# A change to a kernel

A Trainium2 kernel in Tile. Each change is traced through the code before it is run; then its result is given, and at the end why.

## The inputs

From the reference program:

~~~python
D_MODEL = 1024
BATCH = 1
SEQ = 1024
DEPTH = 1
CTX_LEN = 256
GRID_W = 64
LRU_WIDTH = 512
LRU_HEADS = 8
LRU_HEAD_DIM = LRU_WIDTH // LRU_HEADS
LRU_CONV_W = 4
LRU_CONV_LEFT = 2
LRU_C = 8.0
MLA_HEADS = 8
QK_NOPE_DIM = 64
QK_ROPE_DIM = 32
QK_HEAD_DIM = QK_NOPE_DIM + QK_ROPE_DIM
V_HEAD_DIM = 64
Q_LORA_RANK = 256
KV_LORA_RANK = 128
MLA_WIDTH = MLA_HEADS * V_HEAD_DIM
MLA_SCALE = QK_HEAD_DIM ** -0.5
ROPE_PAIRS_PER_AXIS = QK_ROPE_DIM // 4
ROPE_BASE = 10000.0
Q_BLOCK = 128
MIX_WIDTH = LRU_WIDTH + MLA_WIDTH
OFF_GATE = LRU_WIDTH
OFF_CQ = 2 * LRU_WIDTH
OFF_CKV = OFF_CQ + Q_LORA_RANK
OFF_KR = OFF_CKV + KV_LORA_RANK
IN_PROJ_WIDTH = OFF_KR + QK_ROPE_DIM
D_FF = 2816
FFN_CONV_W = 3
FFN_CONV_LEFT = 1
N_MOD = 6
NORM_EPS = 1e-6
kernel_name = "hybrid_rglru_mla_convffn_dit_layer"
~~~

The reference program's inputs, by name, type and shape:

~~~text
x: float32 [1, 1024, 1024]
c: float32 [1, 1024]
ctx: float32 [1, 256, 1024]
c_ctx: float32 [1024]
w_mod: float32 [1, 1024, 6144]
b_mod: float32 [1, 6144]
g_pre_mix: float32 [1, 1024]
g_post_mix: float32 [1, 1024]
g_pre_ffn: float32 [1, 1024]
g_post_ffn: float32 [1, 1024]
w_in: float32 [1, 1024, 1440]
lru_conv_w: float32 [1, 4, 512]
lru_conv_b: float32 [1, 512]
lru_w_a: float32 [1, 2, 8, 64, 64]
lru_b_a: float32 [1, 2, 512]
lru_w_x: float32 [1, 2, 8, 64, 64]
lru_b_x: float32 [1, 2, 512]
lru_lambda: float32 [1, 2, 512]
mla_g_q: float32 [1, 256]
mla_w_uq: float32 [1, 256, 768]
mla_g_kv: float32 [1, 128]
mla_w_ukv: float32 [1, 128, 1024]
w_out: float32 [1, 1024, 1024]
ffn_w_up: float32 [1, 1024, 5632]
ffn_conv_w: float32 [1, 3, 5632]
ffn_conv_b: float32 [1, 5632]
ffn_w_down: float32 [1, 2816, 1024]
~~~

## The kernel

This version passes the check below. Parts that the changes do not touch are left out, as marked.

~~~python
from contextlib import ExitStack
import concourse.bass as bass
import concourse.tile as tile
from concourse import mybir
from concourse._compat import with_exitstack
F32 = mybir.dt.float32
F32R = mybir.dt.float32r
AF = mybir.ActivationFunctionType
ALU = mybir.AluOpType
AX = mybir.AxisListType
PSUM = bass.MemoryType.PSUM
D = 1024
SEQ = 1024
# ... lines 14 to 19 left out
TOKW = 416
# ... lines 21 to 28 left out
def hybrid_layer_kernel(ctx: ExitStack, tc: tile.TileContext, A, out, dump=None):
    nc = tc.nc
    V, S, G, T = nc.vector, nc.scalar, nc.gpsimd, nc.tensor
    cst = ctx.enter_context(tc.tile_pool(name="cst", bufs=1))
    sp_ = ctx.enter_context(tc.tile_pool(name="sp", bufs=4))
    lp = ctx.enter_context(tc.tile_pool(name="lp", bufs=30))
    wp = ctx.enter_context(tc.tile_pool(name="wp", bufs=5))
    rp_ctx = ExitStack()
    rp = rp_ctx.enter_context(tc.tile_pool(name="rp", bufs=12, reuse_waits="tile"))
    cnt = [0]
    def L(dt=F32, shape=(128, 1024)):
        cnt[0] += 1
        return lp.tile(list(shape), dt, tag="L", name=f"l{cnt[0]}")
    def W(dt=F32, shape=(128, 1024)):
        cnt[0] += 1
        return wp.tile(list(shape), dt, tag="W", name=f"w{cnt[0]}")
    def R(dt=F32, shape=(128, 1280)):
        cnt[0] += 1
        return rp.tile(list(shape), dt, tag="R", name=f"r{cnt[0]}")
    def C(shape, dt=F32):
        cnt[0] += 1
        return cst.tile(list(shape), dt, name=f"c{cnt[0]}")
    def f(ap):
        return ap.bitcast(F32)
    def copy(e, o, i):
        if e == "a":
            S.activation(o, i, AF.Copy)
        elif e == "v":
            V.tensor_copy(o, i)
        else:
            G.tensor_scalar(out=o, in0=i, scalar1=1.0, scalar2=1.0, op0=ALU.mult, op1=ALU.mult)
    def lo(e, o, src, hi):
        (V if e == "v" else G).tensor_tensor(o, src, f(hi), ALU.subtract)
# ... lines 62 to 68 stand in the diff
    nc.sync.dma_start(out=ident, in_=A["ident"])
    ropet = C([128, 2, 8, 32])
    nc.sync.dma_start(out=ropet, in_=A["rope"].rearrange("p (c t d) -> p c t d", c=2, t=8))
    ones = C([128, 128])
    V.memset(ones, 1.0)
    def P(name, i=0, n=None):
        o, w = _OFF[name]
        n = w - i if n is None else n
        return pk[:, o + i:o + i + n]
    def rstd_of(dst, ss, n, inv):
        cnt[0] += 1
        vt = sp_.tile([128, 2, 10], F32, tag="rs", name=f"rs{cnt[0]}")
        v, t = vt[:, 0, 0:n], vt[:, 1, 0:n]
        V.tensor_scalar(out=v, in0=ss, scalar1=inv, scalar2=EPS, op0=ALU.mult, op1=ALU.add)
        S.activation(t, v, AF.Sqrt)
        V.reciprocal(out=dst, in_=t)
        V.tensor_tensor(t, dst, dst, ALU.mult)
        V.scalar_tensor_tensor(out=t, in0=t, scalar=-0.5, in1=v, op0=ALU.mult, op1=ALU.mult)
        V.scalar_tensor_tensor(out=dst, in0=t, scalar=1.5, in1=dst, op0=ALU.add, op1=ALU.mult)
    sil = C([128, 16])
# ... lines 89 to 98 left out
    def load_x(i):
        t = xt[i] = W()
        src = A["ctx"][i * 128:(i + 1) * 128, :] if i < 2 else A["x"][(i - 2) * 128:(i - 1) * 128, :]
        nc.sync.dma_start(out=t, in_=src)
    pe_ctx = ExitStack()
    ps0 = pe_ctx.enter_context(tc.tile_pool(name="ps0", bufs=1, space=PSUM, reuse_waits="tile"))
    def mod_raw(b, kp):
        col = (1024 if b < 2 else 0) + (b % 2) * 512
        raw = L(F32, (128, 2, 512))
# ... lines 108 to 115 left out
    def h_stats(g):
        for i in (2 * g, 2 * g + 1):
            junk = W()
            S.activation(junk, xt[i], AF.Square, accum_out=ss[:, i:i + 1])
        sl = slice(2 * g, 2 * g + 2)
        rstd_of(rs[:, sl], ss[:, sl], 2, 1.0 / D)
        for i in (2 * g, 2 * g + 1):
            V.tensor_scalar(out=xt[i], in0=xt[i], scalar1=rs[:, i:i + 1], scalar2=None, op0=ALU.mult)
    def h_tr(g):
        px = px_of[g] = ps0.tile([128, 8, 256], F32, tag="px", name=f"px{g}", bufs=1)
# ... lines 126 to 128 left out
    def h_mod(g):
        px = px_of[g]
        s = 1 if g == 0 else 0
        for kq in range(2):
            if g == 0:
                hhi["c", kq], hlo["c", kq] = L(F32R, (128, 4, 256)), L(F32R, (128, 4, 256))
            else:
                half = (g - 1) // 2
# ... lines 137 to 139 left out
            tmp = L(F32, (128, 4, 256))
# ... lines 141 to 157 left out
    def load_tok(i):
        t = L(F32, (128, 2, TOKW))
        nc.sync.dma_start(out=t, in_=A["w_tok"][:, i * 2 * TOKW:(i + 1) * 2 * TOKW].rearrange("p (k n) -> p k n", k=2))
        wtr.append(t)
    def split_tok(i):
        h_, l_ = R(F32R, (128, 2, TOKW)), R(F32R, (128, 2, TOKW))
        split(wtr[i], h_, l_, "g", "v")
        wt_hi.append(h_)
        wt_lo.append(l_)
    def mod_out(b, mm):
        rows = L(F32, (128, 512))
        S.activation(rows, mm, AF.Copy)
        pt = ps0.tile([128, 4, 128], F32, tag="po", name=f"mt{b}", bufs=2)
        for m in range(4):
            T.transpose(pt[:, m, :], rows[:, m * 128:(m + 1) * 128], ident)
        tlo = C([128, 4, 2])
        V.tensor_copy(tlo, pt[:, :, 2:4])
        V.tensor_tensor(modv[:, b // 2, (b % 2) * 4:(b % 2) * 4 + 4, :], pt[:, :, 0:2], tlo, ALU.add)
    order = [(b, kp) for b in range(4) for kp in range(4)]
    AHEAD = 6
    pend = {q: mod_raw(*q) for q in order[:AHEAD]}
    late = None
    for n, (b, kp) in enumerate(order):
        if kp == 0:
            mm = ps0.tile([128, 512], F32, tag="mm", name=f"mm{b}", bufs=2)
        raw = pend.pop((b, kp))
        hi, lw = L(F32R, (128, 2, 512)), L(F32R, (128, 2, 512))
        split(raw, hi, lw, "a", "v")
        for j in range(2):
            k = kp * 2 + j
            T.matmul(mm, cs[:, k, :], hi[:, j, :], start=(k == 0), stop=False)
            T.matmul(mm, cs[:, k, :], lw[:, j, :], start=False, stop=(k == 7))
# ... lines 190 to 204 stand in the diff
        if kp == 3:
            late = (b, mm)
    mod_out(*late)
    a1 = C([128, 8, 2])
    s1 = C([128, 8, 2])
    bsc = P("bmod", 0, 8)[:, :, None].to_broadcast([128, 8, 2])
    bsh = P("bmod", 8, 8)[:, :, None].to_broadcast([128, 8, 2])
    gpm = P("gpm")[:, :, None].to_broadcast([128, 8, 2])
# ... lines 213 to 225 stand in the diff
        for k in range(8):
            a_hi, a_lo = h_rng(hhi, k, t0, 128), h_rng(hlo, k, t0, 128)
            b_hi, b_lo = wt_hi[k // 2][:, k % 2, :], wt_lo[k // 2][:, k % 2, :]
            T.matmul(po, a_hi, b_hi, start=(k == 0), stop=False)
            T.matmul(po, a_hi, b_lo, start=False, stop=False)
            T.matmul(po, a_lo, b_hi, start=False, stop=(k == 7))
        if i % 2 == 0:
# ... lines 233 to 244 stand in the diff
        def load(k):
# ... lines 246 to 255 stand in the diff
                acc[0] = r
                (G if e == "g" else V).tensor_scalar(out=r, in0=r, scalar1=c, scalar2=1.0, op0=ALU.mult, op1=ALU.mult)
            elif e == "g":
                G.tensor_scalar(out=r, in0=r, scalar1=c, scalar2=1.0, op0=ALU.mult, op1=ALU.mult)
                G.tensor_tensor(acc[0], acc[0], r, ALU.add)
            else:
                V.scalar_tensor_tensor(out=acc[0], in0=r, scalar=c, in1=acc[0], op0=ALU.mult, op1=ALU.add)
        def end():
# ... lines 264 to 271 stand in the diff
                T.matmul(po, ones, acc[0][:, cols], start=True, stop=True)
                if n < 2:
                    x = acc[0][:, cols].rearrange("p (k n) -> p k n", k=4)
# ... lines 275 to 291 stand in the diff
            load_x(2 * g + 4)
            load_x(2 * g + 5)
            h_stats(g + 2)
        if g < 4:
            h_tr(g + 1)
# ... lines 297 to 307 stand in the diff
    CH3 = ((0, 512), (512, 512), (1024, 256))
    def load_w(src):
        t = W()
        nc.sync.dma_start(out=t, in_=src)
        return t
    def prep_w(raw, eh, el):
        hi, lw = W(F32R), W(F32R)
        split(raw, hi, lw, eh, el)
        return hi, lw
    def proj(w, chunks, name):
        hi, lw = w
        po = ps1.tile([128, 1536], F32, tag="big", name=name, bufs=2)
        for k in range(8):
            wh, wl = hi[:, k * 128:(k + 1) * 128], lw[:, k * 128:(k + 1) * 128]
            for t0, n in chunks:
                T.matmul(po[:, t0:t0 + n], wh, h_rng(hhi, k, t0, n), start=(k == 0), stop=False)
            for t0, n in chunks:
                T.matmul(po[:, t0:t0 + n], wh, h_rng(hlo, k, t0, n), start=False, stop=False)
            for t0, n in chunks:
                T.matmul(po[:, t0:t0 + n], wl, h_rng(hhi, k, t0, n), start=False, stop=(k == 7))
        return po
    nl, sp, z, z2, q = (C([128, 8]) for _ in range(5))
    V.tensor_scalar(out=nl, in0=P("lam"), scalar1=-1.0, scalar2=None, op0=ALU.mult)
    V.tensor_tensor(z, nl, P("lam"), ALU.max)
    S.activation(z, z, AF.Exp, scale=-1.0)
    V.tensor_scalar(out=sp, in0=z, scalar1=2.0, scalar2=None, op0=ALU.add)
    V.reciprocal(out=sp, in_=sp)
    V.tensor_tensor(z, z, sp, ALU.mult)
    V.tensor_tensor(z2, z, z, ALU.mult)
    V.tensor_scalar(out=q, in0=z2, scalar1=1.0 / 15, scalar2=None, op0=ALU.mult)
    for d in (13, 11, 9, 7, 5, 3):
        V.scalar_tensor_tensor(out=q, in0=q, scalar=1.0 / d, in1=z2, op0=ALU.add, op1=ALU.mult)
    V.scalar_tensor_tensor(out=q, in0=q, scalar=1.0, in1=z, op0=ALU.add, op1=ALU.mult)
    V.tensor_scalar(out=nl, in0=nl, scalar1=0.0, scalar2=None, op0=ALU.max)
    V.scalar_tensor_tensor(out=sp, in0=q, scalar=2.0, in1=nl, op0=ALU.mult, op1=ALU.add)
    n8, n16, p8 = (C([128, 8]) for _ in range(3))
    V.tensor_scalar(out=n8, in0=sp, scalar1=-8.0, scalar2=None, op0=ALU.mult)
    V.tensor_scalar(out=n16, in0=sp, scalar1=-16.0, scalar2=None, op0=ALU.mult)
    V.tensor_scalar(out=p8, in0=sp, scalar1=8.0, scalar2=None, op0=ALU.mult)
    wg = {}
    def load_wg(m):
        raw = L(F32, (128, 4, 128))
        nc.sync.dma_start(out=raw, in_=A["wg"][:, m * 512:(m + 1) * 512].rearrange("p (i n) -> p i n", i=4))
        t = L(F32R, (128, 2, 4, 128))
        split(raw, t[:, 0], t[:, 1], "g", "g")
        wg[m] = t
    SEG = ((0, SEQ), (SEQ, CTX))
    xc, xch, xcl = {}, {}, {}
    def conv(m, po):
        xr = R()
        S.activation(xr, po[:, 0:NTOK], AF.Copy)
        x = xc[m] = R()
        cw = [P("cw", m * 4 + k, 1) for k in range(4)]
        G.tensor_scalar(out=x, in0=xr, scalar1=cw[2], scalar2=P("cb", m, 1), op0=ALU.mult, op1=ALU.add)
        for o, n in SEG:
            for k, d in ((0, -2), (1, -1), (3, 1)):
                a, b = (o - d, o + n) if d < 0 else (o, o + n - d)
                V.scalar_tensor_tensor(out=x[:, a:b], in0=xr[:, a + d:b + d], scalar=cw[k], in1=x[:, a:b],
                                       op0=ALU.mult, op1=ALU.add)
        xch[m], xcl[m] = R(F32R), R(F32R)
        split(x, xch[m], xcl[m], "g", "v")
    def gate(m, d, g):
        wh, wl = wg[m][:, 0, d * 2 + g, :], wg[m][:, 1, d * 2 + g, :]
        po = ps1.tile([128, 1536], F32, tag="big", name=f"pg{m}{d}{g}", bufs=2)
        for a, n in CH3:
            T.matmul(po[:, a:a + n], wh, xch[m][:, a:a + n], start=True, stop=False)
        for a, n in CH3:
            T.matmul(po[:, a:a + n], wh, xcl[m][:, a:a + n], start=False, stop=False)
        for a, n in CH3:
            T.matmul(po[:, a:a + n], wl, xch[m][:, a:a + n], start=False, stop=True)
# ... lines 378 to 387 stand in the diff
        au = []
        for d in range(2):
            r, i = ri[d]
            c = slice(d * 4 + m, d * 4 + m + 1)
            a, a2 = R(), R()
            S.activation(a, r, AF.Exp, scale=n8[:, c])
            S.activation(a2, r, AF.Exp, scale=n16[:, c])
            S.activation(r, r, AF.Tanh, scale=p8[:, c])
            G.tensor_tensor(i, i, xc[m], ALU.mult)
            V.scalar_tensor_tensor(out=a2, in0=a2, scalar=1.0, in1=r, op0=ALU.add, op1=ALU.mult)
            au.append((a, a2, i, r))
        return au
    def scans(m, au):
        for a, a2, i, h in au:
            S.activation(a2, a2, AF.Sqrt)
        hs = []
        for d in range(2):
            a, a2, i, h = au[d]
            V.tensor_tensor(i, a2, i, ALU.mult)
            if d == 0:
                V.tensor_tensor_scan(out=h[:, SEQ:], data0=a[:, SEQ:], data1=i[:, SEQ:], initial=0.0, op0=ALU.mult, op1=ALU.add)
                V.tensor_tensor_scan(out=h[:, :SEQ], data0=a[:, :SEQ], data1=i[:, :SEQ], initial=h[:, NTOK - 1:NTOK],
                                     op0=ALU.mult, op1=ALU.add)
            else:
                V.tensor_tensor_scan(out=h[:, SEQ:][:, ::-1], data0=a[:, SEQ:][:, ::-1], data1=i[:, SEQ:][:, ::-1],
                                     initial=0.0, op0=ALU.mult, op1=ALU.add)
# ... lines 414 to 443 stand in the diff
            for r in range(2):
# ... lines 445 to 502 stand in the diff
        for i in range(8):
            T.transpose(pt[:, i * 128:(i + 1) * 128], tok_of(i)[:, k * 128:(k + 1) * 128], ident)
        h_, l_ = L(F32R), L(F32R)
        S.activation(h_, pt, AF.Copy, scale=P("gq", k, 1))
# ... lines 507 to 573 stand in the diff
        st += [q_, lambda: ql(slice(0, 512)), lambda: ql(slice(512, 1024))]
        kh, kl = KT[h % 2]
        p, r = h // 2, slice(64 * (h % 2), 64 * (h % 2) + 64)
# ... lines 577 to 588 stand in the diff
            o = 0 if a < SEQ else SEQ
            lo("g", kl[0:64, a:a + n], src[o][:, a - o:a - o + n], kh[0:64, a:a + n])
        st += [k_, kh_, lambda: kl_(0, 512), lambda: (kl_(512, 512), kl_(SEQ, CTX))]
        def v_(ps):
            if h not in VS:
                VS[h] = R(F32R, (128, 5, 2, 128))
            for i in ps:
                x = vraw[i][:, :, h * 64:(h + 1) * 64]
                split(x, VS[h][:, i, :, 0:64], VS[h][:, i, :, 64:128], "a", "g")
        st += [lambda: v_((0, 1, 2)), lambda: v_((3, 4))]
        return st
# ... lines 600 to 602 left out
    ymla = {}
    CK = ((0, 512), (512, 512), (1024, 256))
    UN = ((0, 4), (4, 4), (8, 2))
    stat = C([128, 4, 8])
# ... lines 607 to 611 left out
        (qh, ql), (kh, kl) = QH[h], KT[h % 2]
# ... lines 613 to 616 left out
        V.tensor_reduce(out=stat[:, i % 4, c:c + 1], in_=ps[:, :n], op=ALU.min, axis=AX.X)
    def smax(i):
        st = stat[:, i % 4, :]
        V.tensor_reduce(out=st[:, 3:4], in_=st[:, 0:3], op=ALU.min, axis=AX.X)
    def softmax(i):
        st = stat[:, i % 4, :]
        p = pt_[i] = R()
        for c, (a, n) in enumerate(CK):
            S.activation(p[:, a:a + n], sc.pop((i, c))[:, :n], AF.Exp, scale=-1.0, bias=st[:, 3:4],
                         accum_out=st[:, 4 + c:5 + c])
    def norm_p(i):
        st, p = stat[:, i % 4, :], pt_[i]
        V.tensor_reduce(out=st[:, 7:8], in_=st[:, 4:7], op=ALU.add, axis=AX.X)
        V.reciprocal(out=st[:, 7:8], in_=st[:, 7:8])
        for a, n in ((0, 512), (512, 768)):
            G.tensor_scalar(out=p[:, a:a + n], in0=p[:, a:a + n], scalar1=st[:, 7:8], scalar2=1.0, op0=ALU.mult, op1=ALU.mult)
    def t_unit(i, u):
        j, e = divmod(i, 2)
        c0, n = UN[u]
        if (j, u) not in PH:
# ... lines 637 to 643 stand in the diff
        for c in range(n):
            T.transpose(ps[:, c, :], pt_[i][:, (c0 + c) * 128:(c0 + c + 1) * 128], ident)
        S.activation(hi, ps[:, 0:n, :], AF.Copy)
        V.tensor_tensor(lw, ps[:, 0:n, :], f(hi), ALU.subtract)
    def pv(j, part):
        h, q = j // 4, j % 4
        if part == 0:
            OT[j] = ps3.tile([128, 256], F32, tag="o", name=f"o{j}", bufs=1)
        o = OT[j]
        for c in range(5 * part, 5 * part + 5):
            u = 0 if c < 4 else (1 if c < 8 else 2)
            hi, lw = (x[:, c - UN[u][0], :] for x in PH[j, u])
            v = VS[h][:, c // 2, c % 2, :]
            T.matmul(o, v, hi, start=(c == 0), stop=False)
            T.matmul(o, v, lw, start=False, stop=(c == 9))
        if part == 1:
            if (h, q) in ((0, 0), (2, 0), (4, 0), (6, 0)):
                ymla[h // 2] = L()
            r = slice(64 * (h % 2), 64 * (h % 2) + 64)
            y = ymla[h // 2][r, q * 256:(q + 1) * 256]
            S.activation(y, o[64:128], AF.Copy)
            V.tensor_tensor(y, o[0:64], y, ALU.add)
    for st in prep_steps(0):
        st()
    steps = []
    for i in range(NT + 4):
# ... lines 670 to 687 left out
        if steps and i % 8 < 7:
            for _ in range(2 if i % 8 >= 5 else 1):
                if steps:
                    steps.pop()()
    pe_ctx.close()
    if dump:
        dump("mla", [ymla[p] for p in range(4)])
    x1_d = ctx.enter_context(tc.tile_pool(name="x1d", bufs=1, space=bass.MemoryType.DRAM)).tile([SEQ, D], F32, name="x1")
    a2 = C([128, 8])
    s2 = C([128, 8])
    V.tensor_tensor(a2, mod2[:, 0, :], P("bmod", 16, 8), ALU.add)
    V.scalar_tensor_tensor(out=a2, in0=a2, scalar=1.0, in1=P("gpf"), op0=ALU.add, op1=ALU.mult)
    V.tensor_tensor(s2, mod2[:, 1, :], P("bmod", 24, 8), ALU.add)
    pe_ctx = ExitStack()
    ps4 = pe_ctx.enter_context(tc.tile_pool(name="ps4", bufs=2, space=PSUM, reuse_waits="tile"))
    wo = []
    for k in range(8):
        raw = W()
        nc.sync.dma_start(out=raw, in_=A["w_out"][k * 128:(k + 1) * 128, :])
# ... lines 707 to 715 stand in the diff
    yhl = {}
    def y_half(hf):
        for k in range(8):
            t = yhl[k] = R(F32R, (128, 2, 512))
            split(ysrc[k][:, hf * 512:(hf + 1) * 512], t[:, 0], t[:, 1], "a", "g")
    def out_tile(i):
        po = ps4.tile([128, 1024], F32, tag="o", name=f"po{i}", bufs=2)
        t = slice((i % 4) * 128, (i % 4) * 128 + 128)
        for k in range(8):
            yh, yl = yhl[k][:, 0, t], yhl[k][:, 1, t]
            for w, st, en in ((yh, k == 0, False), (yl, False, k == 7)):
                for n in range(2):
                    T.matmul(po[:, n * 512:(n + 1) * 512], w, wo[k][0][:, n * 512:(n + 1) * 512], start=st, stop=en)
                if st or w is yh:
# ... lines 730 to 732 left out
    def resid(i, po):
        junk = W()
        c = slice(i, i + 1)
        xr = L()
        nc.sync.dma_start(out=xr, in_=A["x"][i * 128:(i + 1) * 128, :])
        S.activation(junk, po, AF.Square, accum_out=ssy[:, c])
        rstd_of(rsy[:, c], ssy[:, c], 1, 1.0 / D)
        z = L()
        V.scalar_tensor_tensor(out=z, in0=po, scalar=rsy[:, c], in1=gt1, op0=ALU.mult, op1=ALU.mult)
        V.tensor_tensor(z, z, xr, ALU.add)
        nc.sync.dma_start(out=x1_d[i * 128:(i + 1) * 128, :], in_=z)
        S.activation(xr, z, AF.Square, accum_out=ssx[:, c])
        rstd_of(rsx[:, c], ssx[:, c], 1, 1.0 / D)
# ... lines 746 to 755 stand in the diff
                for kp in (2 * kq, 2 * kq + 1):
                    h2h[hf, kp], h2l[hf, kp] = L(F32R, (128, 2, 512)), L(F32R, (128, 2, 512))
            tmp = W(F32, (128, 4, 256))
# ... lines 759 to 767 stand in the diff
                split(tmp[:, 2 * j:2 * j + 2, :], h2h[hf, kp][:, :, o:o + 256], h2l[hf, kp][:, :, o:o + 256], "g", "v")
# ... lines 769 to 774 stand in the diff
        if i % 4 == 3:
            h2_group(i // 2 - 1)
            h2_group(i // 2)
    pe_ctx.close()
    if dump:
        dump("h2", [h2h[0, 1], h2l[0, 1], h2h[1, 3], h2l[1, 3]])
    rp_ctx.close()
    NP = FF // 128
    fp = ctx.enter_context(tc.tile_pool(name="fp", bufs=15, reuse_waits="tile"))
    ps5 = ctx.enter_context(tc.tile_pool(name="ps5", bufs=2, space=PSUM, reuse_waits="tile"))
    def Fp(dt=F32, shape=(128, 1024)):
        cnt[0] += 1
        return fp.tile(list(shape), dt, tag="F", name=f"f{cnt[0]}")
    def up(w, j):
        hi, lw = w
        po = ps5.tile([128, 1024], F32, tag="u", name=f"u{j}", bufs=2)
        for k in range(8):
            wh, wl = hi[:, k * 128:(k + 1) * 128], lw[:, k * 128:(k + 1) * 128]
            for x, hh, st, en in ((wh, h2h, k == 0, False), (wh, h2l, False, False), (wl, h2h, False, k == 7)):
# ... lines 794 to 799 left out
        S.activation(x, po, AF.Identity, scale=cw[1], bias=P("fcb", j, 1))
        V.scalar_tensor_tensor(out=x[:, 1:], in0=po[:, :-1], scalar=cw[0], in1=x[:, 1:], op0=ALU.mult, op1=ALU.add)
        V.scalar_tensor_tensor(out=x[:, :-1], in0=po[:, 1:], scalar=cw[2], in1=x[:, :-1], op0=ALU.mult, op1=ALU.add)
        return x
    y2 = [None] * 8
    def prep_dn(j):
        raw = Fp()
        nc.sync.dma_start(out=raw, in_=A["w_dn"][j * 128:(j + 1) * 128, :])
        h_, l_ = Fp(F32R), Fp(F32R)
        split(raw, h_, l_, "a", "g")
        return h_, l_
    def down(js, act, wd, last, fin):
        for i in range(8):
# ... lines 813 to 819 left out
            if y2[i] is None:
                y2[i] = L()
                copy("v", y2[i], po)
            else:
                V.tensor_tensor(y2[i], po, y2[i], ALU.add)
            if last:
                fin(i)
    ssf, rsf = C([128, 8]), C([128, 8])
    def fin(i):
        c = slice(i, i + 1)
        xr = Fp()
        nc.sync.dma_start(out=xr, in_=x1_d[i * 128:(i + 1) * 128, :])
        junk = Fp()
        S.activation(junk, y2[i], AF.Square, accum_out=ssf[:, c])
        rstd_of(rsf[:, c], ssf[:, c], 1, 1.0 / D)
        V.scalar_tensor_tensor(out=y2[i], in0=y2[i], scalar=rsf[:, c], in1=gt2, op0=ALU.mult, op1=ALU.mult)
        G.tensor_tensor(y2[i], y2[i], xr, ALU.add)
        nc.sync.dma_start(out=out[i * 128:(i + 1) * 128, :], in_=y2[i])
    tiles_ = [(j, e) for j in range(NP) for e in range(2)]
    ws = prep_w(load_w(A["w_up"][0]), "a", "v")
    raw = load_w(A["w_up"][NP])
# ... lines 841 to 846 stand in the diff
            ws = prep_w(raw, "a", "v")
        if n + 2 < len(tiles_):
            jj, ee = tiles_[n + 2]
            raw = load_w(A["w_up"][jj + ee * NP])
        if n % 4 == 0 and todo:
            down(todo, act, wd, False, None)
# ... lines 853 to 858 stand in the diff
            wd[j] = prep_dn(j)
        else:
            S.activation(x, x, AF.Silu)
            V.tensor_tensor(x, x, xu, ALU.mult)
            act[j] = (Fp(F32R), Fp(F32R))
# ... lines 864 to 873 stand in the diff
    g = {k: np.asarray(v) for k, v in inputs.items()}
    f32 = np.float32
    def fm(v, n):
        return np.ascontiguousarray(v.reshape(n, 128).T)
    pk = np.zeros((128, NPK), f32)
    def put(name, v):
        o, w = _OFF[name]
# ... lines 881 to 908 left out
    row, col = (t // 64).astype(f32), (t % 64).astype(f32)
# ... lines 910 to 913 left out
    rope = np.stack([cos, sin]).reshape(2, 8, 128, 32).transpose(2, 0, 1, 3)
# ... lines 915 to 923 left out
        "w_fm": tiles(w_in[:, :1024]),
# ... lines 925 to 945 left out
~~~

## The check

Each version is built for the chip and then run in the instruction-level simulator with its race detector on. The run must end, and the outputs must be finite and agree with the reference within bounds. A version can fail by a data race, a semaphore race, a deadlock, NaN or inf, wrong values, a read of memory that it has not written, or a refusal by the build. The simulator fills memory that was never written with NaN and refuses most reads of bytes that still belong to an earlier tile. Tile gives a tile its slot at its first write; tiles of one tag take their slots in the order in which the code first writes them, while other ready work may be reordered; a deadlock over slots is found when the kernel is built.

## Change 1, to the kernel above

~~~diff
--- before.py
+++ after.py
@@ -62,7 +62,6 @@
     def split(src, hi, lo_, eh, el):
         copy(eh, hi, src)
         lo(el, lo_, src, hi)
-    tc_ms = ctx.enter_context(tc.manual_schedule())
     pk = C([128, NPK])
     nc.sync.dma_start(out=pk, in_=A["pk"])
     ident = C([128, 128])
@@ -190,15 +189,15 @@
         if n + AHEAD < len(order):
             q = order[n + AHEAD]
             pend[q] = mod_raw(*q)
-        elif n + AHEAD < len(order) + 4:
-            load_tok(n + AHEAD - len(order))
-        if n == 3:
+        if n in (3, 4, 5, 6):
+            load_tok(n - 3)
+        if n in (9, 10, 11, 12):
+            split_tok(n - 9)
+        if n == 7:
             h_stats(0)
             h_tr(0)
-            load_x(2)
-            load_x(3)
-        if n == 9:
-            h_stats(1)
+        if n + AHEAD >= len(order) and n + AHEAD < len(order) + 2:
+            load_x(n + AHEAD - len(order) + 2)
         if late and kp == 1:
             mod_out(*late)
             late = None
@@ -213,13 +212,13 @@
     V.tensor_tensor(a1, modv[:, 0], bsc, ALU.add)
     V.scalar_tensor_tensor(out=a1, in0=a1, scalar=1.0, in1=gpm, op0=ALU.add, op1=ALU.mult)
     V.tensor_tensor(s1, modv[:, 1], bsh, ALU.add)
-    for i in range(4):
-        split_tok(i)
+    h_stats(1)
     ssq = C([128, 10])
     ssk = C([128, 10])
     rsq = C([128, 10])
     rsk = C([128, 10])
     tokraw = {}
+    junk = C([128, 384], mybir.dt.bfloat16)
     def tok_tile(i):
         t0 = SEQ + i * 128 if i < 2 else (i - 2) * 128
         po = ps0.tile([128, TOKW], F32, tag="po", name=f"po{i}", bufs=2)
@@ -233,12 +232,10 @@
             tokraw[i // 2] = L(F32, (128, 2, TOKW))
         raw = tokraw[i // 2][:, i % 2, :]
         S.activation(raw, po, AF.Copy)
-        junk = R()
         S.activation(junk[:, 0:256], raw[:, 0:256], AF.Square, accum_out=ssq[:, i:i + 1])
         S.activation(junk[:, 256:384], raw[:, 256:384], AF.Square, accum_out=ssk[:, i:i + 1])
     mod2 = C([128, 2, 8])
-    row_d = [ctx.enter_context(tc.tile_pool(name=f"rowd{i}", bufs=1, space=bass.MemoryType.DRAM)).tile([1, D], F32, name=f"row{i}")
-             for i in range(2)]
+    rows_bc = {}
     def mod_steps(n, e, page, psum):
         col = (4, 3, 2, 5)[n]
         raws, acc = {}, {}
@@ -246,10 +243,8 @@
             raws[k] = page()
             nc.sync.dma_start(out=raws[k][:, :D], in_=A["w_mod"][k * 128:(k + 1) * 128, col * 1024:(col + 1) * 1024])
         def step(k):
-            if k == 0:
-                load(0)
-            if k < 7:
-                load(k + 1)
+            for j in ((0, 1) if k == 0 else (k + 1,) if k < 7 else ()):
+                load(j)
             c = sil[:, 2 * k:2 * k + 1]
             r = raws.pop(k)[:, :D]
             if k == 0:
@@ -264,8 +259,9 @@
             if n >= 2:
                 row, gr = page(), page()
                 r0 = 2 * (n - 2)
-                nc.sync.dma_start(out=row[0:1, :D], in_=A["rows"][r0:r0 + 1, :])
-                nc.sync.dma_start(out=gr[0:1, :D], in_=A["rows"][r0 + 1:r0 + 2, :])
+                nc.sync.dma_start(out=row, in_=A["rows"][r0:r0 + 1, :].to_broadcast([128, D]))
+                nc.sync.dma_start(out=gr, in_=A["rows"][r0 + 1:r0 + 2, :].to_broadcast([128, D]))
+                rows_bc[n - 2] = row
             for a in range(2):
                 po = psum()
                 cols = slice(a * 512, (a + 1) * 512)
@@ -275,17 +271,13 @@
                     V.tensor_tensor(x, po.rearrange("p (k n) -> p k n", k=4), ident[:, None, :].to_broadcast([128, 4, 128]), ALU.mult)
                     V.tensor_reduce(out=mod2[:, n, a * 4:(a + 1) * 4], in_=x, op=ALU.add, axis=AX.X)
                 else:
-                    V.tensor_tensor(row[0:1, cols], po[0:1, :], row[0:1, cols], ALU.add)
-                    V.tensor_tensor(row[0:1, cols], row[0:1, cols], gr[0:1, cols], ALU.mult)
-            if n >= 2:
-                nc.sync.dma_start(out=row_d[n - 2], in_=row[0:1, :D])
+                    V.tensor_tensor(row[:, cols], po, row[:, cols], ALU.add)
+                    V.tensor_tensor(row[:, cols], row[:, cols], gr[:, cols], ALU.mult)
         return [lambda k=k: step(k) for k in range(8)] + [end]
     def ps_small():
         cnt[0] += 1
         return ps0.tile([128, 512], F32, tag="po", name=f"pm{cnt[0]}", bufs=2)
-    m0, m1, m2 = (mod_steps(n, e, R, ps_small) for n, e in ((0, "v"), (1, "g"), (2, "v")))
-    mod_todo = [x for p in zip(m0, m1) for x in p] + m2
-    mod_todo.reverse()
+    m0, m1 = (mod_steps(n, e, R, ps_small) for n, e in ((0, "v"), (1, "g")))
     h_mod(0)
     for g in range(5):
         if g < 3:
@@ -297,11 +289,9 @@
             h_mod(g + 1)
         for i in (2 * g, 2 * g + 1):
             tok_tile(i)
-            for _ in range(3):
-                if mod_todo:
-                    mod_todo.pop()()
-    while mod_todo:
-        mod_todo.pop()()
+            if i >= 1:
+                m0[i - 1]()
+                m1[i - 1]()
     pe_ctx.close()
     pe_ctx = ExitStack()
     ps1 = pe_ctx.enter_context(tc.tile_pool(name="ps1", bufs=2, space=PSUM, reuse_waits="tile"))
@@ -378,10 +368,11 @@
         r = R()
         S.activation(r, po[:, 0:NTOK], AF.Sigmoid, bias=P("bx" if g else "ba", d * 4 + m, 1))
         return r
-    gg, ysum = {}, {}
-    def gelu(m, po):
-        gg[m] = L()
-        S.activation(gg[m], po[:, :SEQ], AF.Gelu_apprx_tanh)
+    ysum = {}
+    def gated(m, po):
+        g = R()
+        S.activation(g[:, :SEQ], po[:, :SEQ], AF.Gelu_apprx_tanh)
+        V.tensor_tensor(ysum[m], ysum[m], g[:, :SEQ], ALU.mult)
     def gates(m):
         return [(gate(m, d, 0), gate(m, d, 1)) for d in range(2)]
     def coefs(m, ri):
@@ -414,30 +405,8 @@
                 V.tensor_tensor_scan(out=h[:, :SEQ][:, ::-1], data0=a[:, :SEQ][:, ::-1], data1=i[:, :SEQ][:, ::-1],
                                      initial=h[:, SEQ:SEQ + 1], op0=ALU.mult, op1=ALU.add)
             hs.append(h)
-        h = hs[0][:, :SEQ]
-        G.tensor_tensor(h, h, hs[1][:, :SEQ], ALU.add)
-        ysum[m] = gg[m]
-        V.tensor_tensor(gg[m], gg[m], h, ALU.mult)
-    order = [0, 4, 1, 5, 2, 6, 3, 7]
-    ws = prep_w(load_w(A["w_fm"][0]), "a", "v")
-    raw = load_w(A["w_fm"][4])
-    for n, m in enumerate(order):
-        po = proj(ws, CH3 if m < 4 else CH3[:2], f"pf{m}")
-        if n < 7:
-            ws = prep_w(raw, "a", "v")
-            if n < 6:
-                raw = load_w(A["w_fm"][order[n + 2]])
-        if m < 4:
-            load_wg(m)
-            conv(m, po)
-            if m:
-                au = coefs(m - 1, gates(m - 1))
-        else:
-            gelu(m - 4, po)
-            if m > 4:
-                scans(m - 5, au)
-    rstd_of(rsq, ssq, 10, 1.0 / 256)
-    rstd_of(rsk, ssk, 10, 1.0 / 128)
+        ysum[m] = L()
+        G.tensor_tensor(ysum[m], hs[0][:, :SEQ], hs[1][:, :SEQ], ALU.add)
     def rope(dst, src, cos, sin, t1, t2):
         V.tensor_tensor(t1, src, cos, ALU.mult)
         for e in range(2):
@@ -445,58 +414,81 @@
                 o, i = slice(16 * r + 8 * e, 16 * r + 8 * e + 8), slice(16 * r + 8 * (1 - e), 16 * r + 8 * (1 - e) + 8)
                 V.tensor_tensor(t2[..., o], src[..., i], sin[..., o], ALU.mult)
         V.tensor_tensor(dst, t1, t2, ALU.add)
-    kt = L(F32, (128, 10, 96))
-    G.memset(kt[:, :, 0:64], 0.0)
+    def tok_of(i):
+        i = i + 2 if i < 8 else i - 8
+        return tokraw[i // 2][:, i % 2, :]
     kt1, kt2 = C([128, 2, 32]), C([128, 2, 32])
-    for p in range(5):
-        raw = tokraw[p]
-        for j in range(2):
-            i = 2 * p + j
-            V.tensor_scalar(out=raw[:, j, 256:384], in0=raw[:, j, 256:384], scalar1=rsk[:, i:i + 1], scalar2=None, op0=ALU.mult)
-            if p:
-                V.tensor_scalar(out=raw[:, j, 0:256], in0=raw[:, j, 0:256], scalar1=rsq[:, i:i + 1], scalar2=None, op0=ALU.mult)
-        if p == 0:
-            V.tensor_copy(kt[:, 8:10, 64:96], raw[:, :, 384:416])
+    kt = []
+    def tok_norm():
+        rstd_of(rsq, ssq, 10, 1.0 / 256)
+        rstd_of(rsk, ssk, 10, 1.0 / 128)
+        k_ = L(F32, (128, 10, 96))
+        kt.append(k_)
+        G.memset(k_[:, :, 0:64], 0.0)
+        for p in range(5):
+            raw = tokraw[p]
+            for j in range(2):
+                i = 2 * p + j
+                V.tensor_scalar(out=raw[:, j, 256:384], in0=raw[:, j, 256:384], scalar1=rsk[:, i:i + 1], scalar2=None, op0=ALU.mult)
+                if p:
+                    V.tensor_scalar(out=raw[:, j, 0:256], in0=raw[:, j, 0:256], scalar1=rsq[:, i:i + 1], scalar2=None, op0=ALU.mult)
+            if p == 0:
+                V.tensor_copy(k_[:, 8:10, 64:96], raw[:, :, 384:416])
+            else:
+                t = 2 * (p - 1)
+                rope(k_[:, t:t + 2, 64:96], raw[:, :, 384:416], ropet[:, 0, t:t + 2, :], ropet[:, 1, t:t + 2, :], kt1, kt2)
+    ckl_ = []
+    def ckv_t():
+        hi, lw, cx = L(F32R), L(F32R), L(F32R, (128, 2, 256))
+        ckl_.extend((hi, lw, cx))
+        for c0, n in ((0, 4), (4, 4), (8, 2)):
+            pt = ps1.tile([128, 512], F32, tag="sm", name=f"ck{c0}", bufs=2)
+            for i in range(n):
+                T.transpose(pt[:, i * 128:(i + 1) * 128], tok_of(c0 + i)[:, 256:384], ident)
+            w = n * 128
+            o = slice(c0 * 128, c0 * 128 + w)
+            h_, l_ = (hi[:, o], lw[:, o]) if c0 < 8 else (cx[:, 0, :], cx[:, 1, :])
+            S.activation(h_, pt[:, :w], AF.Copy, scale=P("gkv"))
+            V.scalar_tensor_tensor(out=l_, in0=pt[:, :w], scalar=P("gkv"), in1=f(h_), op0=ALU.mult, op1=ALU.subtract)
+    def ck(e, a, n):
+        return ckl_[e][:, a:a + n] if a < SEQ else ckl_[2][:, e, a - SEQ:a - SEQ + n]
+    order = [0, 1, 2, 4, 3, 5, 6, 7]
+    after = {1: 0, 2: 1, 3: 2, 5: 3}
+    ws = prep_w(load_w(A["w_fm"][0]), "a", "v")
+    raw = load_w(A["w_fm"][1])
+    for n, m in enumerate(order):
+        po = proj(ws, CH3 if m < 4 else CH3[:2], f"pf{m}")
+        if n < 7:
+            ws = prep_w(raw, "g", "v")
+            if n < 6:
+                raw = load_w(A["w_fm"][order[n + 2]])
+        if m < 4:
+            load_wg(m)
+            conv(m, po)
         else:
-            t = 2 * (p - 1)
-            rope(kt[:, t:t + 2, 64:96], raw[:, :, 384:416], ropet[:, 0, t:t + 2, :], ropet[:, 1, t:t + 2, :], kt1, kt2)
-    scans(3, coefs(3, gates(3)))
+            gated(m - 4, po)
+        if m in after:
+            au = coefs(after[m], gates(after[m]))
+            if m == 5:
+                tok_norm()
+            scans(after[m], au)
+        if m == 6:
+            ckv_t()
+            raw = load_w(A["w_ukv"])
+            wkh, wkl = prep_w(raw, "g", "g")
     pe_ctx.close()
     pe_ctx = ExitStack()
     ps2 = pe_ctx.enter_context(tc.tile_pool(name="ps2", bufs=4, space=PSUM, reuse_waits="tile"))
     def PB(shape=(128, 1024)):
         cnt[0] += 1
         return ps2.tile(list(shape), F32, tag="b2", name=f"pb{cnt[0]}", bufs=4)
-    def tok_of(i):
-        i = i + 2 if i < 8 else i - 8
-        return tokraw[i // 2][:, i % 2, :]
-    wuq, wukv = [], []
+    wuq = []
     for k in range(2):
-        raw = W(F32, (128, 768))
+        raw = L(F32, (128, 768))
         nc.sync.dma_start(out=raw, in_=A["w_uq"][:, k * 768:(k + 1) * 768])
         h_, l_ = L(F32R, (128, 768)), L(F32R, (128, 768))
-        split(raw, h_, l_, "a", "g")
+        split(raw, h_, l_, "g", "g")
         wuq.append((h_, l_))
-    raw = W()
-    nc.sync.dma_start(out=raw, in_=A["w_ukv"])
-    wkh, wkl = L(F32R), L(F32R)
-    split(raw, wkh, wkl, "a", "g")
-    ckh, ckl = R(F32R), R(F32R)
-    KT = [(R(F32R), R(F32R)) for _ in range(2)]
-    for c0, n in ((0, 8), (8, 2)):
-        pt = PB()
-        for i in range(n):
-            T.transpose(pt[:, i * 128:(i + 1) * 128], tok_of(c0 + i)[:, 256:384], ident)
-        o, w = c0 * 128, n * 128
-        S.activation(ckh[:, o:o + w], pt[:, :w], AF.Copy, scale=P("gkv"))
-        V.scalar_tensor_tensor(out=ckl[:, o:o + w], in0=pt[:, :w], scalar=P("gkv"), in1=f(ckh[:, o:o + w]),
-                               op0=ALU.mult, op1=ALU.subtract)
-        pt = PB()
-        for i in range(n):
-            T.transpose(pt[0:96, i * 128:(i + 1) * 128], kt[:, c0 + i, :], ident)
-        for kh, kl in KT:
-            S.activation(kh[64:96, o:o + w], pt[64:96, :w], AF.Copy)
-            V.tensor_tensor(kl[64:96, o:o + w], pt[64:96, :w], f(kh[64:96, o:o + w]), ALU.subtract)
     cqh, cql = [], []
     for k in range(2):
         pt = PB()
@@ -507,67 +499,90 @@
         V.scalar_tensor_tensor(out=l_, in0=pt, scalar=P("gq", k, 1), in1=f(h_), op0=ALU.mult, op1=ALU.subtract)
         cqh.append(h_)
         cql.append(l_)
-    vraw = []
-    for p in range(5):
+    vraw = {}
+    def values(p):
         pv = PB((128, 2, 512))
         for j in range(2):
-            t = slice((2 * p + j) * 128, (2 * p + j) * 128 + 128)
-            T.matmul(pv[:, j, :], ckh[:, t], wkh[:, 512:], start=True, stop=False)
-            T.matmul(pv[:, j, :], ckh[:, t], wkl[:, 512:], start=False, stop=False)
-            T.matmul(pv[:, j, :], ckl[:, t], wkh[:, 512:], start=False, stop=True)
-        v = L(F32, (128, 2, 512))
+            t = (2 * p + j) * 128
+            T.matmul(pv[:, j, :], ck(0, t, 128), wkh[:, 512:], start=True, stop=False)
+            T.matmul(pv[:, j, :], ck(0, t, 128), wkl[:, 512:], start=False, stop=False)
+            T.matmul(pv[:, j, :], ck(1, t, 128), wkh[:, 512:], start=False, stop=True)
+        v = vraw[p] = L(F32, (128, 2, 512))
         copy("a" if p % 2 else "v", v, pv)
-        vraw.append(v)
     kctx = L(F32, (128, 4, 256))
-    kraw = []
-    for p in range(4):
+    kraw = {}
+    def keys(p):
         pk_, pc = PB(), PB()
         m = slice(p * 128, (p + 1) * 128)
         for a, n in CH3:
             o = pk_[:, a:a + n] if a < SEQ else pc[:, 0:n]
-            T.matmul(o, wkh[:, m], ckh[:, a:a + n], start=True, stop=False)
-            T.matmul(o, wkh[:, m], ckl[:, a:a + n], start=False, stop=False)
-            T.matmul(o, wkl[:, m], ckh[:, a:a + n], start=False, stop=True)
-        v = L()
+            T.matmul(o, wkh[:, m], ck(0, a, n), start=True, stop=False)
+            T.matmul(o, wkh[:, m], ck(1, a, n), start=False, stop=False)
+            T.matmul(o, wkl[:, m], ck(0, a, n), start=False, stop=True)
+        v = kraw[p] = L()
         copy("v", v, pk_)
         copy("a", kctx[:, p, :], pc[:, 0:256])
-        kraw.append(v)
-    qt = []
+    qt = {}
     qs = W(F32, (128, 2, 8, 32))
     q1, q2 = qs[:, 0], qs[:, 1]
-    for half in range(2):
-        qr = []
-        for i in range(4 * half, 4 * half + 4):
-            pq = PB((128, 2, 512))
-            t = slice(i * 128, (i + 1) * 128)
-            for n in range(2):
-                m = slice(n * 384, (n + 1) * 384)
-                for k in range(2):
-                    T.matmul(pq[:, n, 0:384], cqh[k][:, t], wuq[k][0][:, m], start=(k == 0), stop=False)
-                    T.matmul(pq[:, n, 0:384], cqh[k][:, t], wuq[k][1][:, m], start=False, stop=False)
-                    T.matmul(pq[:, n, 0:384], cql[k][:, t], wuq[k][0][:, m], start=False, stop=(k == 1))
-            q = L(F32, (128, 8, 96))
-            S.activation(q.rearrange("p (n h) d -> p n (h d)", n=2), pq[:, :, 0:384], AF.Copy, scale=-(96.0 ** -0.5))
-            cs_, sn_ = (ropet[:, c, i, None, :].to_broadcast([128, 8, 32]) for c in range(2))
-            rope(q[:, :, 64:96], q[:, :, 64:96], cs_, sn_, q1, q2)
-            qr.append(q)
-        for h in range(8):
-            if half == 0:
-                qt.append(L())
+    qr = {}
+    def queries(i):
+        pq = PB((128, 2, 512))
+        t = slice(i * 128, (i + 1) * 128)
+        for n in range(2):
+            m = slice(n * 384, (n + 1) * 384)
+            for k in range(2):
+                T.matmul(pq[:, n, 0:384], cqh[k][:, t], wuq[k][0][:, m], start=(k == 0), stop=False)
+                T.matmul(pq[:, n, 0:384], cqh[k][:, t], wuq[k][1][:, m], start=False, stop=False)
+                T.matmul(pq[:, n, 0:384], cql[k][:, t], wuq[k][0][:, m], start=False, stop=(k == 1))
+        q = qr[i] = R(F32, (128, 8, 96))
+        S.activation(q.rearrange("p (n h) d -> p n (h d)", n=2), pq[:, :, 0:384], AF.Copy, scale=-(96.0 ** -0.5))
+        cs_, sn_ = (ropet[:, c, i, None, :].to_broadcast([128, 8, 32]) for c in range(2))
+        rope(q[:, :, 64:96], q[:, :, 64:96], cs_, sn_, q1, q2)
+    def q_trans(half, h):
+        if half == 0:
+            qt[h] = L()
+        pt = PB()
+        for j in range(4):
+            T.transpose(pt[0:96, j * 128:(j + 1) * 128], qr[4 * half + j][:, h, :], ident)
+        copy("a" if h % 2 else "v", qt[h][0:96, half * 512:(half + 1) * 512], pt[0:96, 0:512])
+    KT = [(R(F32R), R(F32R)) for _ in range(2)]
+    def k_rope():
+        for c0, n in ((0, 8), (8, 2)):
+            o, w = c0 * 128, n * 128
             pt = PB()
-            for j in range(4):
-                T.transpose(pt[0:96, j * 128:(j + 1) * 128], qr[j][:, h, :], ident)
-            copy("a" if h % 2 else "v", qt[h][0:96, half * 512:(half + 1) * 512], pt[0:96, 0:512])
+            for i in range(n):
+                T.transpose(pt[0:96, i * 128:(i + 1) * 128], kt[0][:, c0 + i, :], ident)
+            for kh, kl in KT:
+                S.activation(kh[64:96, o:o + w], pt[64:96, :w], AF.Copy)
+                V.tensor_tensor(kl[64:96, o:o + w], pt[64:96, :w], f(kh[64:96, o:o + w]), ALU.subtract)
+    for p in range(5):
+        values(p)
+    for p in range(4):
+        keys(p)
+    k_rope()
+    for i in range(5):
+        queries(i)
+    for h in range(4):
+        q_trans(0, h)
+    queries(5)
+    for h in range(4, 8):
+        q_trans(0, h)
+    queries(6)
+    queries(7)
+    for h in range(8):
+        q_trans(1, h)
     pe_ctx.close()
     if dump:
-        dump("y", [gg[m] for m in range(4)])
+        dump("y", [ysum[m] for m in range(4)])
     pe_ctx = ExitStack()
     ps3 = pe_ctx.enter_context(tc.tile_pool(name="ps3", bufs=1, space=PSUM, reuse_waits="tile"))
     QH, VS = {}, {}
+    kcx = ropet[0:64, 0].rearrange("p t d -> p (t d)")
     def prep_steps(h):
         st = []
         def q_():
-            QH[h] = (L(F32R), L(F32R))
+            QH[h] = (W(F32R), W(F32R))
             copy("a", QH[h][0][0:96], qt[h][0:96])
         def ql(c):
             lo("g", QH[h][1][0:96, c], qt[h][0:96, c], QH[h][0][0:96, c])
@@ -577,12 +592,12 @@
         src = {}
         def k_():
             if h % 2:
-                src["k"] = R()
-                copy("g", src["k"][0:64, 0:SEQ], kraw[p][r])
-                copy("g", src["k"][0:64, SEQ:], kctx[r, p, :])
+                src["k"] = W()
+                copy("g", src["k"][0:64, :], kraw[p][r])
+                copy("g", kcx, kctx[r, p, :])
         def kh_():
             for a, n in SEG:
-                x = src["k"][0:64, a:a + n] if h % 2 else (kraw[p][r] if a == 0 else kctx[r, p, :])
+                x = (src["k"][0:64, :] if a == 0 else kcx) if h % 2 else (kraw[p][r] if a == 0 else kctx[r, p, :])
                 src[a] = x
                 copy("a", kh[0:64, a:a + n], x)
         def kl_(a, n):
@@ -637,7 +652,7 @@
             if u < 2:
                 PH[j, u] = (L(F32R, (128, 4, 256)), L(F32R, (128, 4, 256)))
             else:
-                x = W(F32R, (128, 2, 2, 256))
+                x = R(F32R, (128, 2, 2, 256))
                 PH[j, u] = (x[:, 0], x[:, 1])
         hi, lw = (x[:, :, e * 128:(e + 1) * 128] for x in PH[j, u])
         ps = ps3.tile([128, 4, 128], F32, tag="t", name=f"t{i}_{u}", bufs=2)
@@ -707,9 +722,7 @@
         h_, l_ = L(F32R), L(F32R)
         split(raw, h_, l_, "a", "g")
         wo.append((h_, l_))
-    gt1 = L()
-    nc.sync.dma_start(out=gt1, in_=row_d[0].to_broadcast([128, D]))
-    ysrc = [gg[m] for m in range(4)] + [ymla[p] for p in range(4)]
+    ysrc = [ysum[m] for m in range(4)] + [ymla[p] for p in range(4)]
     ssy, rsy, ssx, rsx = (C([128, 8]) for _ in range(4))
     h2h, h2l = {}, {}
     xn = {}
@@ -746,10 +759,10 @@
         V.tensor_scalar(out=xr, in0=z, scalar1=rsx[:, c], scalar2=None, op0=ALU.mult)
         xn[i] = xr
     def h2_group(g):
-        px = ps4.tile([128, 8, 256], F32, tag="px", name=f"qx{g}", bufs=1)
+        px = [ps4.tile([128, 4, 256], F32, tag="px", name=f"qx{g}{q}", bufs=2) for q in range(2)]
         for i in (2 * g, 2 * g + 1):
             for k in range(8):
-                T.transpose(px[:, k, (i % 2) * 128:(i % 2) * 128 + 128], xn[i][:, k * 128:(k + 1) * 128], ident)
+                T.transpose(px[k // 4][:, k % 4, (i % 2) * 128:(i % 2) * 128 + 128], xn[i][:, k * 128:(k + 1) * 128], ident)
         hf, o = g // 2, (g % 2) * 256
         for kq in range(2):
             if g % 2 == 0:
@@ -759,9 +772,9 @@
             for j in range(4):
                 k = kq * 4 + j
                 if j < 2:
-                    S.activation(tmp[:, j, :], px[:, k, :], AF.Identity, scale=a2[:, k:k + 1], bias=s2[:, k:k + 1])
+                    S.activation(tmp[:, j, :], px[kq][:, j, :], AF.Identity, scale=a2[:, k:k + 1], bias=s2[:, k:k + 1])
                 else:
-                    V.tensor_scalar(out=tmp[:, j, :], in0=px[:, k, :], scalar1=a2[:, k:k + 1], scalar2=s2[:, k:k + 1],
+                    V.tensor_scalar(out=tmp[:, j, :], in0=px[kq][:, j, :], scalar1=a2[:, k:k + 1], scalar2=s2[:, k:k + 1],
                                     op0=ALU.mult, op1=ALU.add)
             for j in range(2):
                 kp = 2 * kq + j
@@ -769,6 +782,10 @@
     y_half(0)
     for i in range(8):
         po = out_tile(i)
+        if i == 0:
+            for st in mod_steps(2, "v", L, lambda: ps4.tile([128, 1024], F32, tag="px", name="pm2", bufs=2)[:, 0:512]):
+                st()
+            gt1 = rows_bc[0]
         if i == 3:
             y_half(1)
         resid(i, po)
@@ -841,6 +858,8 @@
     act, wd = {}, {}
     todo = None
     GR = 2
+    m3 = mod_steps(3, "v", L, lambda: ps5.tile([128, 1024], F32, tag="u", name="pm3", bufs=2)[:, 0:512])
+    m3.reverse()
     for n, (j, e) in enumerate(tiles_):
         po = up(ws, j + e * NP)
         if n + 1 < len(tiles_):
@@ -853,6 +872,8 @@
             for q in todo:
                 del act[q], wd[q]
             todo = None
+        if n >= 8 and n % 4 == 3 and m3:
+            m3.pop()()
         x = conv3(j + e * NP, po)
         if e == 0:
             xu = x
@@ -864,10 +885,7 @@
             split(x, act[j][0], act[j][1], "a", "v")
             if j % GR == GR - 1:
                 todo = list(range(j - GR + 1, j + 1))
-    for st in mod_steps(3, "v", Fp, lambda: ps5.tile([128, 1024], F32, tag="u", name="pm3", bufs=2)[:, 0:512]):
-        st()
-    gt2 = L()
-    nc.sync.dma_start(out=gt2, in_=row_d[1].to_broadcast([128, D]))
+    gt2 = rows_bc[1]
     down(todo, act, wd, True, fin)
 def _layout(inputs):
     import numpy as np
~~~

### Trace

1. Hunks in diff order.
 - `manual_schedule` is dropped, so Tile may reorder ready work.
 - Mod loop: `load_tok` moves to n=3..6, `split_tok` to n=9..12 (R tag), `h_stats(0)`/`h_tr(0)` to n=7, `load_x(2)`, `load_x(3)` to n=10, 11 (W tag), and `h_stats(1)` after the loop.
 - `junk` becomes one bf16 constant tile of 768 bytes.
 - `row_d` in DRAM is replaced by full-width broadcast rows in `rows_bc`.
 - Gate vectors: steps n=0, 1 stay in R, n=2 moves to the out-projection (L, PSUM tag "px"), n=3 is spread through the FFN (L, tag "u").
 - `gelu` becomes `gated`, `gg` becomes `ysum`, and the projection order changes.
 - New `ckv_t` with PSUM tag "sm"; `tok_norm` moves into the loop; `wkh`, `wkl` move to W.
 - `qr` moves to R, QH and `src["k"]` to W, the third PH tile to R; `kcx` aliases `ropet`.
 - `h2_group` splits px into two tiles.

2. Removal of the manual schedule. Could a consumer overtake its producer? All engines and DMAs touch pool tiles, so Tile's dependency tracking orders them; no hand-written wait exists to go with the removed line. What remains is slot deadlock, counted below.

3. W in the mod loop, 5 slots. Loads of x tiles 0 and 1 are in left-out lines. Then come two junks, xt2, xt3 and two junks: at `h_stats(1)` the live ones are at most xt0..xt3 plus one junk, 5, and the second junk waits for the first, whose only writer is its Square. At g=0, xt4 and xt5 take slots that `h_tr(0)` or the junks released. No cycle.

4. R with `mod_steps`, 12 slots. `wt_hi` and `wt_lo` hold 8. Step 0 of m0 and m1 takes 2+2, total 12. Step 1 of m0 does `load(2)` before raw 1 is consumed: a 13th tile. Does it block? Raw 1's multiply-add writes `acc[0]`, an existing tile, so it can run and free its slot while the DMA waits. It closes. The calls `m0[i - 1]()` run for i=1..9, indices 0..8; each list has 8 steps plus `end`, 9 entries, so every step runs and `mod2` is complete before `a2` reads it.

5. `junk` bf16: output of an ACT Square, with `accum_out` in fp32 `ssq`/`ssk`. The accumulator adds fp32 results, as the Trainium skill says on activation tables, and bf16 is legal here in SBUF. Nothing reads `junk`. The constant pool grows by 768 bytes; its total cannot be formed, since `NPK` and several constants are left out.

6. Projection order `[0, 1, 2, 4, 3, 5, 6, 7]`, `after = {1: 0, 2: 1, 3: 2, 5: 3}`. Does `gated` read `ysum` before it exists? m=4 needs `ysum[0]`, made at m=1; m=5 needs `ysum[1]`, made at m=2; m=6 needs `ysum[2]`, made at m=3; m=7 needs `ysum[3]`, made by `scans(3)` at m=5. All precede. `scans(m)` frees the coefficients before the next `coefs`. R peak in `coefs(0)`: xc0, three for m=1, four gates, four a/a2 = 12, after xch0 and xcl0 are freed by the gate matmuls.

7. PSUM in ps1: "big" 1536 fp32 is 3 banks × 2 = 6; "sm" 512 fp32 is 1 × 2 = 2. Total 8 banks, exactly full.

8. h takes 16 for x tokens (hi and lo, 32 KiB each) and 4 for context; tokraw 5: 25. At m=3: wg2, wg3, a raw, ysum0 and ysum1 make 30. At m=5 kt and ysum3 come after `proj(3)`, the last user of the 1024..1279 chunk, so 4 context tiles are free. At `ckv_t`: 16 + 5 + 4 ysum + kt + 3 = 29. It fits.

9. `ckv_t` indices: c0=0, 4 fill hi/lw columns 0..1023; c0=8, n=2 fills `cx[:, 0, :]` and `cx[:, 1, :]`, width 256. `ck(0, 1152, 128)` gives `ckl_[2][:, 0, 128:256]`, and `(1024, 256)` the whole row. The reads are normalised data, since `tok_norm` ran at m=5.

10. W at n=6: hi7, lw7, raw of `w_ukv`, wkh, wkl = 5, once proj 6 releases its pair; `raw` for m=7 was already split. Later qs, then QH pairs: heads h and h+1 take 4 and an odd head's `src["k"]` the fifth. QH[h+2] needs QH[h] released by head h's scores, which need no newer W tile. It closes.

11. L in the attention preparation: after the last projection ysum 4, kt 1, ckl 3, tokraw 5, wuq 4 and cq 4 with transients stay under 30. At `q_trans(0, 7)`: ysum 4, wuq 4, cq 4, vraw 5, kctx 1, kraw 4, qt 8 = 30. ckl and kt are released by `keys` and `k_rope`, written earlier. Exactly full, without a 31st. R there: KT 4 plus qr 8 = 12; KT is first written in `k_rope`, before `queries(0)`.

12. `kcx`: [64, 8, 32] flattened to 256 fp32. Who last reads `ropet`? `queries(7)`, before any `k_`; the write-after-read is tracked through the same tile. Each odd head writes it in `k_`, reads it in `kh_` and `kl_`, and the next writer is two heads later. The copy moves partitions 64..127 to 0..63 on the same engine as the removed one did; both have legal 64-partition starts.

13. R in attention: KT 4 and VS 2 leave 6 for `p` tiles and the third PH tiles. The loop body is left out, so the lag between `softmax` and `t_unit` is not visible; `range(NT + 4)` bounds it at about 4. Releasing a `p` needs one PH tile and PH needs its pair of `p`; with src["k"] gone from R, three `p` and two PH fit. Only a much longer unseen lag would cycle. L gains, as QH left it.

14. Out-projection: ps4 "o" 2×2 banks plus "px" 2×2 banks = 8. `mod_steps(2)` runs before `resid(0)`; `gt1 = rows_bc[0]` is bound first. L: ysum 4, ymla 4, wo 16 = 24, plus acc, r, next = 27; afterwards 25 with gt1, plus xr and z. At i=3 `y_half(1)` has released ysum and ymla, so h2's 8 fit. At i=7, 16+1+8+4+1 = 30; `h2_group(2)` takes slots of wo, which `out_tile(7)` has finished. In `h2_group`, ACT reads j=0,1 (bank 0 of a px tile) and DVE j=2,3 (bank 1).

15. Are broadcast rows right? `ones` as stationary makes every partition of po the column sum, so `row` on all 128 partitions equals the former single row. Operands [128, 512], at most one from PSUM per Vector instruction; legal.

16. FFN: `n >= 8 and n % 4 == 3` hits 11, 15, ..., 43, nine times for nine entries, so `end` runs at n=43 and `rows_bc[1]` exists for `gt2`. L: h2 16, y2 8, three more = 27, plus `xu` and `conv3`'s x: at most 29. At n=43 `po` holds one "u" slot until `conv3`; the two pm3 tiles pass through the other in turn. No cycle.

17. Weighing: no named read lacks its writer, and every visible count closes. The riskiest new access is the tight L pool at `q_trans(0, h)`, closed by `k_rope()` and `keys(p)` standing before it. Residual risk: constant-pool bytes and the unseen attention lag. The forecast is a pass.

Verdict before the run: it passes the check (chance of passing: 80 in 100).

### Result

The version passed the check.

## Why change 1 passed

A near version deadlocked:

~~~text
DeadlockException: Deadlock detected!
Tile l319_2215 (needed by I-2221, InstTensorCopy from kernel.py::57) is waiting for a slot of tag 'L' of pool 'lp' (bufs=30); all of that tag's slots are held by l206_1271, l224_1441, l246_1669, l261_1805, l262_1858, l266_1916, l267_1917, l268_1918, l274_2002, l275_2003, l277_2008, l278_2009, l280_2021, l281_2022, l283_2034, l284_2035, l285_2038, l292_2051, l294_2060, l296_2069, l298_2078, l300_2087, l302_2102, l304_2123, l306_2144, l308_2165, l311_2184, l314_2198, l315_2201, l317_2208.
[cut]
~~~

From that version to this one (the hunks that bear on the fault; 4 others are left out):

~~~diff
--- before.py
+++ after.py
@@ -537,5 +536,5 @@
                 T.matmul(pq[:, n, 0:384], cqh[k][:, t], wuq[k][1][:, m], start=False, stop=False)
                 T.matmul(pq[:, n, 0:384], cql[k][:, t], wuq[k][0][:, m], start=False, stop=(k == 1))
-        q = qr[i] = L(F32, (128, 8, 96))
+        q = qr[i] = R(F32, (128, 8, 96))
         S.activation(q.rearrange("p (n h) d -> p n (h d)", n=2), pq[:, :, 0:384], AF.Copy, scale=-(96.0 ** -0.5))
         cs_, sn_ = (ropet[:, c, i, None, :].to_broadcast([128, 8, 32]) for c in range(2))
@@ -560,11 +559,11 @@
     for p in range(5):
         values(p)
-    for i in range(4):
+    for p in range(4):
+        keys(p)
+    k_rope()
+    for i in range(5):
         queries(i)
-    keys(0)
-    keys(1)
     for h in range(4):
         q_trans(0, h)
-    queries(4)
     queries(5)
     for h in range(4, 8):
@@ -572,9 +571,6 @@
     queries(6)
     queries(7)
-    keys(2)
-    k_rope()
     for h in range(8):
         q_trans(1, h)
-    keys(3)
     pe_ctx.close()
     if dump:
~~~

The riskiest place is tag L at `q_trans`. The near version's slots can be identified by counting names: ysum 4, kt 1, ckv tiles 3, `wuq` 4, `cqh`/`cql` 4, `kctx` 1, `vraw` 5, `qr` 4, `kraw` 2 and `qt` 2 make 30. The waiting l319 is then `qt[2]`, written by `copy("a" if h % 2 else "v", ...)` in `q_trans(0, 2)`. What would free slots is written after it: `keys(2)`, `keys(3)` and `k_rope()` end the ckv tiles and kt, `queries(7)` ends `wuq` and `cqh`/`cql`, and `q_trans(0, 7)` ends `qr[0]` to `qr[3]`.

The deciding rule, stated with the check and consistent with the message, is that tiles of one tag are first written in code order. `queries(7)`, `keys(2)`, `keys(3)` and `q_trans(0, 7)` would end those tiles with PE instructions that need no L tile themselves, and so would `k_rope()`. But the `PB()` tiles of all five stand behind those of `q_trans(0, 2)`, `q_trans(0, 3)`, `queries(4)` and `queries(5)`, which fill the four "b2" slots and cannot be emptied without an L slot. So `qt[2]` waits for ever.

The passing version has both edits. `keys(p)` and `k_rope()` come first, and `R(F32, (128, 8, 96))` takes `qr` out of L. At `q_trans(0, 7)` L then holds 4+4+4+1+5+4+8 = 30. By count (not run), the new order with `qr` in L needs 31 by `q_trans(0, 3)`.

On a chip. No chip run of this version is shown, and a pass in the simulator leaves that open.

The trace in hindsight. The forecast was right. Step 11 decided it: its L sum of 30 at `q_trans(0, 7)` recounts correctly, with kt and the ckv tiles already released.

One number there is false: "KT 4 plus qr 8 = 12". `q_trans(0, 4)` to `q_trans(0, 7)` end `qr[0]` to `qr[3]` before `queries(6)`, so at most 6 `qr` tiles live together and R holds 10.

Step 13 rested on the left-out attention loop ("about 4"), step 8 on left-out shapes of the h tiles, and step 3 on left-out loads. The pass settles step 17's two doubts for the build and simulator: constant-pool space and the unseen lag.

To carry over. When loads and stages of a kernel are moved among slot-limited tags, sum the live tiles of each tag at every first write, and check that each release the next tile needs is written earlier in the code, or need not wait for that tile's write, be it by data, by a slot that must wait behind that tile or by a fixed engine order such as `manual_schedule`, as with raw 1 in step 4.
